# A change to a kernel

A Trainium2 kernel in Tile for eight cores. Each change is traced through the code before it is run; then its result is given, and at the end why.

## The inputs

From the reference program:

~~~python
D_MODEL = 1024
BATCH = 1
SEQ = 1024
DEPTH = 1
HEAD_DIM = 64
N_Q_HEADS = 8
N_KV_HEADS = 2
Q_PER_KV = N_Q_HEADS // N_KV_HEADS
ATTN_WIDTH = N_Q_HEADS * HEAD_DIM
KV_WIDTH = N_KV_HEADS * HEAD_DIM
WINDOW = 128
BLOCK = 128
N_BUCKETS = 32
MAX_DISTANCE = 128
SSM_HEAD_DIM = 64
SSM_HEADS = 8
SSM_GROUPS = 2
HEADS_PER_GROUP = SSM_HEADS // SSM_GROUPS
SSM_WIDTH = SSM_HEADS * SSM_HEAD_DIM
D_STATE = 128
CONV_K = 4
CHUNK = 128
XBC_WIDTH = SSM_WIDTH + 2 * SSM_GROUPS * D_STATE
MIX_WIDTH = ATTN_WIDTH + SSM_WIDTH
IN_WIDTH = ATTN_WIDTH + 2 * KV_WIDTH + SSM_WIDTH + XBC_WIDTH + SSM_HEADS
D_FF = -(-8 * D_MODEL // (3 * 256)) * 256
EPS = 1e-6
kernel_name = "hymba_swa_sink_ssd_adaln_block"
_first_inputs = setup_float32
_narrow_inputs = setup_float32
~~~

The reference program's inputs, by name, type and shape, before any split over the cores:

~~~text
x: bfloat16 [1, 1024, 1024]
c: bfloat16 [1, 1024]
ada_w: bfloat16 [1, 1024, 6144]
ada_b: bfloat16 [1, 6144]
norm1: bfloat16 [1, 1024]
w_in: bfloat16 [1, 1024, 2312]
conv_w: bfloat16 [1, 4, 1024]
conv_b: bfloat16 [1, 1024]
dt_bias: bfloat16 [1, 8]
A_log: bfloat16 [1, 8]
D_skip: bfloat16 [1, 8]
sinks: bfloat16 [1, 8]
attn_out_norm: bfloat16 [1, 512]
ssm_out_norm: bfloat16 [1, 512]
w_o: bfloat16 [1, 1024, 1024]
norm2: bfloat16 [1, 1024]
w_gate_up: bfloat16 [1, 1024, 5632]
w_down: bfloat16 [1, 2816, 1024]
rel_bias: bfloat16 [32, 8]
final_norm: bfloat16 [1024]
~~~

## The kernel

This version passes the check below. Parts that the changes do not touch are left out, as marked.

~~~python
from contextlib import ExitStack
import ml_dtypes
import numpy as np
from concourse import bass, mybir
from concourse.libnrt import (
    TRN2_NUM_CORES_PER_NODE as NODE,
    PhysicalAddress,
    get_dma_mask_from_physical,
    logical_to_physical_core_id,
)
I32 = mybir.dt.int32
BF, F16, F32 = mybir.dt.bfloat16, mybir.dt.float16, mybir.dt.float32
F = mybir.ActivationFunctionType
A = mybir.AluOpType
AX = mybir.AxisListType.X
EPS = 1e-6
NEG = -1.0e30
ALL8 = ("core_a", "core_b", "hbm")
def input_shard_spec():
    return {
        "c": (None, ALL8),
        "ada_w": (None, ALL8, None),
# ... lines 23 to 31 left out
def _bucket(dist):
    n = np.maximum(dist, 0)
    large = 16 + (np.log(np.maximum(n, 1) / 16) / np.log(128 / 16) * 16).astype(np.int32)
    return np.where(n < 16, n, np.minimum(large, 31)).astype(np.int32)
def _consts():
# ... lines 37 to 51 left out
    for r in range(8):
        p = r // 2
        row = np.zeros(16, np.float32)
        row[0] = NEG if p == 0 else 0.0
        row[1] = 0.0 if p == 0 else 1.0
        for q in range(3):
            row[2 + q] = 1.0 if q < p else 0.0
            row[5 + q] = 0.0 if q < p else 1.0
        row[8 + 2 * p] = row[9 + 2 * p] = 1.0
        flags[r] = row
    return mats.astype(bf), onehot.astype(bf), flags
def _phys(lg, n4):
    return logical_to_physical_core_id(lg, n4, trn_type="TRN2")
def _arms(tc, engines):
    for arm in tc.SwitchCoreId(engines, n=4 * NODE):
        n4 = arm.node_id_4 & 1
        r = arm.logical % 8
        base = arm.logical % NODE - r
        me = arm.pa.phys
        def route(rank, base=base, n4=n4, me=me):
            to = _phys(base + rank, n4)
            pa = PhysicalAddress.from_phys(to)
            return dict(pid=pa.pnc, routing_id=pa.rid, dma_engine_mask=get_dma_mask_from_physical(me, to))
        def incoming(rank, base=base, n4=n4, me=me):
            return bin(get_dma_mask_from_physical(_phys(base + rank, n4), me)).count("1")
        yield r, route, incoming
def kernel(tc, ins, outs):
    nc = tc.nc
    V, S, G, T = nc.vector, nc.scalar, nc.gpsimd, nc.tensor
# ... lines 81 to 86 left out
    EXPLN, TANH = "natural_log_exp_and_others", "exp_and_others"
    ET = mybir.EngineType
    es = ExitStack()
    with es:
# ... lines 91 to 93 left out
        dp = es.enter_context(tc.tile_pool(name="dp", bufs=1, space=bass.MemoryType.DRAM))
        def ps(shape, dt=F32, name="ps"):
            return pp.tile(shape, dt, name=name, tag="b")
        def ct(shape, dt, name, tag=None):
            return cp.tile(shape, dt, name=name, tag=tag or name)
        def after(a, *bs):
            for b in bs:
                tc.add_manual_dep(
                    a.ins,
                    b.ins.name,
                    mybir.DependencyInfo(mybir.DependencyClass.Sync, mybir.DependencyReason.DATA),
                    reason="order",
                )
# ... lines 107 to 112 left out
        rx2 = ct([128, 2, 1024], BF, "rx2")
        gath = ct([128, 2, 3, 1024], BF, "gath")
        gs = ct([128, 3, 2], F32, "gs")
        cc = es.enter_context(
            tc.collective(
                replica_groups=[list(range(8))],
                shared_outs=[ag1[:], ag2[:], agA[:], agD[:], agT[:], rx[:], rx2[:], gath[:], gs[:]],
                sems=24,
            )
        )
        es.enter_context(tc.manual_schedule(engines={ET.PE, ET.Activation, ET.DVE, ET.Pool, ET.SP}))
        sems = list(cc.sems)
        sem = sems.pop
# ... lines 126 to 130 left out
        nc.scalar.dma_start(out=ada[:, 1024:2048], in_=ins["ada_w"][0, :, 1024:2048])
        queue = [nc.sync.dma_start(out=ada[:, 0:1024], in_=ins["ada_w"][0, :, 0:1024])]
        S.preload_act_table_set(EXPLN)
        relb = ct([33, 4], BF, "relb")
        V.memset(relb[:], 1.0)
# ... lines 136 to 138 left out
        def ld(dst, src, depth=2, gate=None):
            d = nc.sync.dma_start(out=dst, in_=src)
            if len(queue) >= depth:
                after(d, queue[-depth])
            if gate is not None:
                after(d, gate)
            queue.append(d)
        pid = nc.sync.partition_id()
        par = pid % 2
        p0 = pid // 2
        prA = ct([56, 128], BF, "prA")
        G.dma_start(out=prA[48:56, :], in_=row(ins["norm1"], 8))
# ... lines 151 to 156 left out
        ld(mats[:, 0:128], mats_d[:, 0:128], 8)
        nc.sync.dma_start(out=prA[0:48, :], in_=row(ins["ada_b"], 48))
        prB = ct([20, 128], BF, "prB")
        cwx = ins["conv_w"][0, :, bass.ds(gpar * 256, 256)].rearrange("k (u f) -> k u f", u=2)
        G.dma_start(out=prB[0:8, :], in_=cwx)
        cwb = ins["conv_w"][0].rearrange("k (s f) -> k s f", f=256)[:, 2:4, bass.ds(gpar * 128, 128)]
        G.dma_start(out=prB[8:16, :], in_=cwb)
        cbx = ins["conv_b"][0, bass.ds(gpar * 256, 256)].rearrange("(u f) -> u f", u=2)
        cbb = ins["conv_b"][0].rearrange("(s f) -> s f", f=256)[2:4, bass.ds(gpar * 128, 128)]
        G.dma_start(out=prB[16:18, :], in_=cbx)
        G.dma_start(out=prB[18:20, :], in_=cbb)
# ... lines 168 to 183 left out
        def rstd(dst, ms):
            n = ms.shape[-1]
            l = wk.tile([128, 4], F32, name="lnr")
            S.activation(l[:, 0:n], ms, F.Ln, bias=eps[:])
            S.activation(dst, l[:, 0:n], F.Exp, scale=-0.5)
        def rsq(dst, ms):
            G.tensor_tensor(dst, ms, nhalf[:, 0 : ms.shape[-1]], A.pow)
        def sum_eps(dst, src, wgt, scale=1.0):
            j_ = wk.tile([128, 256], BF, name="sj")
            V.tensor_tensor_reduce(j_[:, 0 : src.shape[-1]], src, wgt, scale, EPS, A.mult, A.add, dst)
        ce = ct([128, 1], F32, "ce")
        cond = ct([128, 1], F16, "cond")
        S.activation(ce[:], c_in[:], F.Exp, scale=-1.0)
        hrow = ct([1, 16], BF, "hrow")
        hnames = ("dt_bias", "A_log", "D_skip", "sinks")
        for n in range(2):
            nc.scalar.dma_start(out=hrow[:, 4 * n : 4 * n + 4], in_=ins[hnames[n]])
        V.tensor_scalar(ce[:], ce[:], 1.0, None, A.add)
        V.reciprocal(ce[:], ce[:])
        V.tensor_tensor(cond[:], ce[:], c_in[:], A.mult)
        kzf = kz[:].rearrange("p e f -> p (e f)")
        def warm(*ns):
            p_ = ps([128, 512], name="warm")
            for n in ns:
                T.matmul(p_[:, 0:n], kzf[:, 0:128], kzf[:, 0:n], start=True, stop=True)
# ... lines 209 to 220 left out
        cc.wait_inc(s_, n1, acquire=[ag1[:]])
        fb = ct([4, 384], BF, "fb")
        fdr = dp.tile([4, 384], BF, name="fdr")
# ... lines 224 to 227 left out
        def square_v(dst, src, acc, init=0.0):
            V.tensor_tensor_reduce(dst, src, src, 1.0 / 1024, init, A.mult, A.add, acc)
        square_v(sqv[:], xt[:, 2, :], ss[:, 2:3])
        V.tensor_copy(fb[:], pf[:])
        G.dma_start(out=fdr[:], in_=fb[:])
        id16 = ct([128, 128], F16, "id16")
        G.tensor_copy(id16[:], ident)
        bias = ct([128, 4, 256], BF, "bias")
        fd = fdr[:]
        win_ap = bass.AP(tensor=fd.tensor, offset=fd.offset + 1, ap=[[1, 128], [384, 4], [1, 256]])
# ... lines 238 to 243 left out
        flags = ct([128, 16], F32, "flags")
        nc.sync.dma_start(out=flags[:], in_=flags_d[bass.ds(pid, 1), :, :].rearrange("o p f -> (o p) f"))
        ld(wz[:, :, 256:260], win[:, :, bass.ds(par * 4 + 2304, 4)], 8)
        ld(wx[:, :, 256:384], win[:, :, bass.ds(par * 128 + 1792, 128)], 8)
        for n in range(2, 4):
            nc.sync.dma_start(out=hrow[:, 4 * n : 4 * n + 4], in_=ins[hnames[n]])
        ld(mats[:, 128:512], mats_d[:, 128:512], 4)
        ld(wq[:, :, 0:256], win[:, :, bass.ds(par * 256, 256)], 4)
        ld(wq[:, :, 256:320], win[:, :, bass.ds(par * 64 + 512, 64)], 4)
        ld(bias[:], win_ap, 4)
        ld(wx[:, :, 384:512], win[:, :, bass.ds(par * 128 + 2048, 128)], 3)
        ld(ada[:, 2048:4096], ins["ada_w"][0, :, 2048:4096], 3)
# ... lines 256 to 259 left out
        def load_mid(gate):
            ld(ada[:, 4096:6144], ins["ada_w"][0, :, 4096:6144], 3, gate=gate)
            nc.sync.dma_start(out=prC[0:2, :], in_=row(ins["attn_out_norm"], 2))
            nc.sync.dma_start(out=prC[2:4, :], in_=row(ins["ssm_out_norm"], 2))
            nc.sync.dma_start(out=prC[4:12, :], in_=row(ins["norm2"], 8))
            wo_parts = [(wo[:, f, :], wov[bass.ds(par * 256 + o, 128), :]) for f, o in ((1, 128), (0, 0), (3, 640), (2, 512))]
            late_loads.extend(wo_parts[0:2])
            load_wg0()
            for part in wo_parts[:1:-1]:
                ld(*part, 4)
# ... lines 270 to 276 left out
        for o, n in ((0, 256), (256, 256), (512, 512), (1024, 384)):
            c_ = slice(o, o + n)
            for ks in ((slice(0, 6), slice(6, 8)) if o == 256 else (slice(0, 8),)):
                late_loads.append((wg[:, ks, c_], wgu_in[:, ks, bass.ds(par * 1408 + o, n)]))
            late_loads.append((wu[:, :, c_], wgu_in[:, :, bass.ds(par * 1408 + 2816 + o, n)]))
        wg0 = late_loads.pop(0)
        load_wg0 = lambda: ld(*wg0, 4)
        late_loads.reverse()
        def load_more(n, gate=None, depth=2):
            for _ in range(min(n, len(late_loads))):
                dst, src = late_loads.pop()
                ld(dst, src, depth, gate=gate)
                gate = None
# ... lines 290 to 293 left out
        warm(512, 512, 256)
        S.activation(sq[:], xt[:, 1, :], F.Square, scale=1.0 / 32, accum_out=ss[:, 1:2])
        S.activation(sq[:], xt[:, 0, :], F.Square, scale=1.0 / 32, accum_out=ss[:, 0:1])
        pc = ct([128, 56], F32, "pc")
        V.tensor_copy(pc[:], ptp[:])
# ... lines 299 to 301 left out
        def taps(u, e=V):
            for k in range(5):
                c_ = 16 + u if k == 4 else 2 * k + u if u < 2 else 6 + 2 * k + u
                e.tensor_scalar(diag[:, 4 * k + u, :], ident, pcb[:, c_ : c_ + 1], 0.5, A.mult, A.mult)
        mod = ct([128, 48], F32, "mod")
        a1 = ct([128, 8], F32, "a1")
        V.tensor_reduce(mod[:, 0:16], ag1[:].rearrange("p r j -> p j r"), AX, A.add)
        V.tensor_tensor(mod[:, 0:16], mod[:, 0:16], pc[:, 0:16], A.add)
        rstd(rs[:], ss[:, 0:3])
        dgx = ct([128, 3, 128], F16, "dgx")
        for t in (1, 2):
            V.tensor_scalar(dgx[:, t, :], ident, rs[:, t : t + 1], None, A.mult)
        S.activation(dgx[:, 0, :], ident, F.Copy, scale=rs[:, 0:1])
        V.scalar_tensor_tensor(a1[:], mod[:, 8:16], 1.0, pc[:, 48:56], A.add, A.mult)
        triuf = ct([128, 128], F32, "triuf")
        taps(0, G)
# ... lines 318 to 328 left out
        for k in range(8):
            if k % 2 == 0:
                V.tensor_scalar(hT[:, k, :], pxt[k][:], a1[:, k : k + 1], mod[:, k : k + 1], A.mult, A.add)
            else:
                S.activation(hT[:, k, :], pxt[k][:], F.Identity, bias=mod[:, k : k + 1], scale=a1[:, k : k + 1])
        def b2(ap):
            return ap.unsqueeze(1).to_broadcast([128, 2, 4])
        def jr(ap):
            return ap.rearrange("p (j r) -> p j r", r=4)
        def b64(ap, n=4):
            return ap.unsqueeze(2).to_broadcast([128, n, 64])
        def hv(ap):
            return ap.rearrange("p (r d) -> p r d", d=64)
# ... lines 342 to 344 left out
        def kproj_mm(k0, k1, a=0, b=256):
            if k0 == 0:
                pk[a] = ps([128, 256], name="pk")[:, 0 : b - a]
            for k in range(k0, k1):
                T.matmul(pk[a], wq[:, k, 256:384], hT[:, k, a:b], start=k == 0, stop=k == 7)
        def kproj_out(a=0, b=256):
            S.activation(kz[0:64, 0, a:b], pk[a][0:64, :], F.Copy)
            S.activation(kz[64:128, 1, a:b], pk[a][64:128, :], F.Copy)
        def qproj(j, us=(0, 1)):
            pq = at[j].setdefault("pq", {})
            for u in us:
                pq[u] = ps([128, 128], name="pq")
                for k in range(8):
                    T.matmul(
                        pq[u][:],
                        wq[:, k, u * 128 : u * 128 + 128],
                        hT[:, k, 128 + j * 128 : 256 + j * 128],
                        start=k == 0,
                        stop=k == 7,
                    )
        def qproj_out(j):
            pq = at[j]["pq"]
            for u in range(2):
                S.activation(qT[:, u, j * 128 : j * 128 + 128], pq[u][:], F.Copy, scale=0.125)
        bias0 = ct([128, 4, 256], BF, "bias0")
        sb = ct([128, 4, 256], F32, "sb")
        xbT = ct([128, 4, 264], F16, "xbT")
        px = {}
        def x_mm(u, k, a=0, b=259):
            T.matmul(px[u][:, a:b], wx[:, k, u * 128 : u * 128 + 128], hT[:, k, 125 + a : 125 + b], start=k == 0, stop=k == 7)
        def x_out(u, a=0, b=259, e=V):
            if a == 0:
                V.tensor_scalar(xbT[:, u, 0:3], px[u][:, 0:3], flags[:, 1:2], None, A.mult)
                a = 3
            if e is S:
                S.activation(xbT[:, u, a:b], px[u][:, a:b], F.Copy)
            else:
                V.tensor_copy(xbT[:, u, a:b], px[u][:, a:b])
        ya = ct([128, 2, 256], F16, "ya")
        ssA = ct([128, 2], F32, "ssA")
        def scores(j):
            a = at[j]
            a["nm"] = wk.tile([128, 4], F32, name="nm")
            a["esk"] = wk.tile([128, 4], F32, name="esk")
            a["rsum"] = wk.tile([128, 4], F32, name="rsum")
# ... lines 390 to 402 left out
        def rowmax_u(j, u, es=(0, 1)):
            a = at[j]
            for e in es:
                h = 2 * u + e
                b_ = (bias0, bias)[j][:, h, ::-1]
                V.tensor_tensor_reduce(
                    sb[:, h, :], a["s"][u][:, e, :], b_, -1.0, nsnk[:, h : h + 1], A.add, A.min, a["nm"][:, h : h + 1]
                )
        def rowmax_fin(j, u):
            a = at[j]
            h = slice(2 * u, 2 * u + 2)
            V.tensor_tensor(a["esk"][:, h], snk[:, h], a["nm"][:, h], A.add)
        def probs_u(j, u):
            rowmax_u(j, u)
            rowmax_fin(j, u)
            probs(j, 2 * u, 2 * u + 2)
        def probs(j, h0=0, h1=4):
            a = at[j]
            if h0 == 0:
                a["P"] = wk.tile([128, 4, 256], F16, name="Pm", tag="a")
            for h in range(h0, h1):
                S.activation(
                    a["P"][:, h, :],
                    sb[:, h, :],
                    F.Exp,
                    scale=-1.0,
                    bias=a["nm"][:, h : h + 1],
                    accum_out=a["rsum"][:, h : h + 1],
                )
            if h1 == 4:
                S.activation(a["esk"][:], a["esk"][:], F.Exp)
        def ptrans_u(j, u):
            a = at[j]
            p_ = ps([128, 4, 128], F16, "ppt")
            a["ppt", u] = p_
            for e in range(2):
                for s_ in range(2):
                    T.transpose(p_[:, 2 * e + s_, :], a["P"][:, 2 * u + e, s_ * 128 : s_ * 128 + 128], id16[:])
        def ptcopy_u(j, u):
            a = at[j]
            if u == 0:
                a["PT"] = wk.tile([128, 8, 128], F16, name="PT", tag="b")
                V.tensor_copy(a["PT"][:, 0:4, :], a["ppt", 0][:])
            else:
                S.activation(a["PT"][:, 4:8, :], a["ppt", 1][:], F.Copy)
        def ptrans(j):
            ptrans_u(j, 0)
            ptrans_u(j, 1)
        def denom(j):
            a = at[j]
            V.tensor_tensor(a["rsum"][:], a["rsum"][:], a["esk"][:], A.add)
            V.reciprocal(a["rsum"][:], a["rsum"][:])
        def ptcopy(j):
            ptcopy_u(j, 0)
            ptcopy_u(j, 1)
            denom(j)
        def pvalue(j):
            a = at[j]
            po = ps([128, 4, 64], name="po")
            for h in range(4):
                for s_ in range(2):
                    T.matmul(po[:, h, :], a["PT"][:, 2 * h + s_, :], vt[:, j + s_, :], start=s_ == 0, stop=s_ == 1)
            V.tensor_tensor(hv(ya[:, j, :]), po[:], b64(a["rsum"][:]), A.mult)
            sj = wk.tile([128, 256], BF, name="sj")
            at[j]["ss_ready"] = S.activation(sj[:], ya[:, j, :], F.Square, scale=512 ** -0.5, accum_out=ssA[:, j : j + 1])
            s_ = sem()
            n_ = cc.remote_dma_broadcast_einops(agA[:, j, :], ssA[:, j : j + 1], remote_sem=s_, repeat="R p f -> S p (R f)")
            cc.wait_inc(s_, n_, acquire=[agA[:, j, :]])
        ltd = ct([128, 2, 2, 4, 128], BF, "ltd")
        def decay_ops(j, ns, e=S):
            for n in ns:
                hl, r = n // 4, n % 4
                d = (dtA, dlo)[hl]
                sc = d[:, 4 * j + r : 4 * j + r + 1]
                if e is S:
                    S.activation(ltd[:, j, hl, r, :], triu, F.Copy, scale=sc)
                else:
                    e.tensor_scalar(ltd[:, j, hl, r, :], triu, sc, None, A.mult)
        xcT = ct([128, 4, 256], BF, "xcT")
        cv = {}
        def conv_mm(u, a=0, b=256):
            pcv = ps([128, 256], name="pcv")[:, 0 : b - a]
            cv[u] = pcv
            T.matmul(pcv, diag[:, 16 + u, :], ones16[:, a:b], start=True, stop=False)
            for k in (3, 2, 1, 0):
                T.matmul(pcv, diag[:, 4 * k + u, :], xbT[:, u, a + k : b + k], start=False, stop=k == 0)
        def conv_act(u, a=0, b=256):
            conv_act_s(u, a, b)
            conv_act_v(u, a, b)
        cth = {}
        def conv_act_s(u, a, b):
            cth[u] = wk.tile([128, 256], F32, name="th", tag="c")
            S.activation(cth[u][:, a:b], cv[u], F.Tanh)
        def conv_act_v(u, a, b):
            V.scalar_tensor_tensor(xcT[:, u, a:b], cth[u][:, a:b], 1.0, cv[u], A.add, A.mult)
        def mod2_send():
            pm2 = ps([128, 32], name="pm2")
            for j in range(32):
                at[0]["pm2"] = T.matmul(pm2[:, j : j + 1], ada[:, 2048 + j * 128 : 2176 + j * 128], cond[:], start=True, stop=True)
            m2 = ct([128, 32], F32, "m2")
            at[0]["m2"] = S.activation(m2[:], pm2[:], F.Copy)
            s_ = sem()
            n2 = cc.remote_dma_broadcast_einops(ag2[:], m2[:], remote_sem=s_, repeat="R p f -> S p R f")
            cc.wait_inc(s_, n2, acquire=[ag2[:]])
        g16 = ct([128, 32], F16, "g16")
        red = ct([128, 2, 32], F32, "red")
        def mod2_recv():
            V.tensor_reduce(red[:, 0, :], ag2[:].rearrange("p r j -> p j r"), AX, A.add)
            G.tensor_tensor(mod[:, 16:48], red[:, 0, :], pc[:, 16:48], A.add)
            G.tensor_copy(g16[:, 0:8], mod[:, 16:24])
        def mod2_rest():
            G.tensor_copy(g16[:, 24:32], mod[:, 24:32])
            G.tensor_scalar(red[:, 1, 0:8], mod[:, 32:40], 1.0, None, A.add)
            G.tensor_tensor(g16[:, 16:24], red[:, 1, 0:8], pcn[:, 4:12], A.mult)
            G.tensor_scalar(g16[:, 8:16], mod[:, 40:48], 0.5, None, A.mult)
        rows24 = ct([24, 128], F16, "rows24")
        gdr = dp.tile([8, 128], F16, name="gdr")
        def param_rows():
            pg = ps([24, 128], F16, name="psh")
            T.transpose(pg[:], g16[:, 8:32], id16[:])
            S.activation(rows24[:], pg[:], F.Copy)
        def load_gb1():
            nc.sync.dma_start(out=gdr[:], in_=rows24[0:8, :])
            gd = gdr[:]
            ld(gb[:, 1], bass.AP(tensor=gd.tensor, offset=gd.offset, ap=[[0, 128], [1, 1024]]))
        def spread_h(n, hf, dst, later=False):
            pg = ps([128, 512], name="pg")
            for j in range(4):
                c_ = n * 8 + hf * 4 + j
                T.matmul(
                    pg[:, j * 128 : j * 128 + 128],
                    g16[:, c_ : c_ + 1].to_broadcast([128, 128]),
                    id16[:],
                    start=True,
                    stop=True,
                )
            def copy():
                S.activation(dst[:, hf * 512 : hf * 512 + 512], pg[:], F.Copy)
# ... lines 541 to 548 left out
        def zproj(j, pz=None, ks=range(8)):
            if pz is None:
                pz = ps([128, 256], name="pz")
            for k in ks:
                T.matmul(pz[:, 0:256], hT[:, k, 128 + j * 128 : 256 + j * 128], wz[:, k, 0:256], start=k == 0, stop=k == 7)
            return pz
        def zsilu(j, src):
            zsilu_s(j, src)
            zsilu_v(j, src)
        def zsilu_s(j, src):
            at[j]["zth"] = wk.tile([128, 256], F16, name="zth")
            S.activation(at[j]["zth"][:], src, F.Tanh, scale=0.5)
        def zsilu_v(j, src):
            th = at[j]["zth"]
            V.scalar_tensor_tensor(zs[:, j, :], th[:], 1.0, src, A.add, A.mult)
        mid = ct([128, 3, 1024], BF, "mid", "wd")
        W = mid[:, 0].rearrange("p (j r f) -> p j r f", j=2, r=4)
        mst = mid[:, 1:3].rearrange("p j f -> p (j f)")[:, 0:1536].rearrange("p (j q f) -> p j q f", j=2, q=3)
        def ssd_mats_mm(j):
            pb = ps([128, 4, 128], name="pb")
            for hl in range(2):
                T.matmul(
                    pb[:].rearrange("p r f -> p (r f)"),
                    slow,
                    ltd[:, j, hl].rearrange("p r f -> p (r f)"),
                    start=hl == 0,
                    stop=hl == 1,
                )
            return pb
        def ssd_mats_exp(j, pb):
            L = wk.tile([128, 4, 128], BF, name="L", tag="b")
            S.activation(L[:], pb[:], F.Exp)
            at[j]["L"] = L
        def ssd_mats(j):
            ssd_mats_exp(j, ssd_mats_mm(j))
        def ssd_cb(j):
            cs = slice(j * 128, j * 128 + 128)
            pcb_ = ps([128, 128], name="pcb")
            T.matmul(pcb_[:], xcT[:, 2, cs], xcT[:, 3, cs], start=True, stop=True)
            at[j]["cb"] = pcb_
        def ssd_cbm(j):
            cbm = wk.tile([128, 128], BF, name="cbm")
            at[j]["cbm"] = cbm
            V.tensor_tensor(cbm[:], at[j]["cb"][:], triu, A.mult)
        def ssd_w(j):
            cbm = at[j]["cbm"]
            V.tensor_tensor(W[:, j], at[j]["L"][:], cbm[:].unsqueeze(1).to_broadcast([128, 4, 128]), A.mult)
        def ssd_y(j):
            py = ps([128, 256], name="py")
            for r in range(4):
                o = slice(r * 64, r * 64 + 64)
                T.matmul(py[:, o], W[:, j, r, :], xdt[:, j, o], start=True, stop=False)
                T.matmul(py[:, o], dI[:, r, :], xr[:, j, o], start=False, stop=True)
            at[j]["py"] = py
        wts = ct([128, 2, 3, 4], F32, "wts")
        De = ct([128, 3, 4], F32, "De")
        agDq = agD[:].rearrange("p (q g) f -> p q g f", g=2)
        fl4 = lambda c_: flags[:, c_ : c_ + 3].unsqueeze(2).to_broadcast([128, 3, 4])
        def carry_weights():
            G.tensor_tensor(De[:], agDq[:, 0:3, bass.ds(gpar, 1), :].rearrange("p q g f -> p q (g f)"), fl4(2), A.mult)
            G.tensor_tensor(De[:], De[:], fl4(5), A.add)
            G.tensor_copy(wts[:, 0], fl4(2))
            G.tensor_tensor(wts[:, 0, 1, :], wts[:, 0, 1, :], De[:, 2, :], A.mult)
            G.tensor_tensor(De[:, 1, :], De[:, 1, :], De[:, 2, :], A.mult)
            G.tensor_tensor(wts[:, 0, 0, :], wts[:, 0, 0, :], De[:, 1, :], A.mult)
            G.tensor_tensor(wts[:, 1], wts[:, 0], cd[:, 0, :].unsqueeze(1).to_broadcast([128, 3, 4]), A.mult)
        yT = ct([128, 2, 4, 128], BF, "yT")
        agTq = agT[:].rearrange("p (q g) f -> p q g f", g=2)
        def carry(j, e=V):
            m_ = mst[:, j].rearrange("p q (r d) -> p q r d", d=64)
            src = agTq[:, 0:3, bass.ds(vpar if e is V else gpar, 1), :].rearrange("p q g (r d) -> p q (g r) d", d=64)
            e.tensor_tensor(m_, src, wts[:, j].unsqueeze(3).to_broadcast([128, 3, 4, 64]), A.mult)
        def state_out(j, terms=range(4)):
            cs = slice(j * 128, j * 128 + 128)
            if 0 in terms:
                at[j]["pyo"] = ps([128, 256], name="pyo")
            pyo = at[j]["pyo"]
            for n in terms:
                if n < 3:
                    T.matmul(pyo[:], xcT[:, 3, cs], mst[:, j, n, :], start=n == 0, stop=n == 2 and j == 0)
                elif j:
                    T.matmul(pyo[:], xcT[:, 3, cs], S0[:], start=False, stop=True)
        def mix_pre(j):
            yc = wk.tile([128, 256], F32, name="yc", tag="c")
            at[j]["yc"] = yc
            V.tensor_tensor(hv(yc[:]), hv(at[j]["pyo"][:]), b64(ecd[:, 4 * j : 4 * j + 4]), A.mult)
        def mix_gate(j):
            yg = wk.tile([128, 256], BF, name="yg")
            at[j]["yg"] = yg
            V.tensor_tensor(yg[:], at[j]["py"][:], at[j]["yc"][:], A.add)
            V.tensor_tensor(yg[:], yg[:], zs[:, j, :], A.mult)
        def attn_stat(j):
            ra = wk.tile([128, 1], F32, name="ra")
            at[j]["ra"] = ra
            sum_eps(ra[:], agA[:, j, :], flags[:, 8:16])
            rsq(ra[:], ra[:])
        def attn_dg(j):
            ra = at[j]["ra"]
            dg = wk.tile([128, 128], F16, name="dg")
            V.tensor_scalar(dg[:], id16[:], ra[:], None, A.mult)
            at[j]["dg"] = dg
        def mix_norm(j, between=None):
            yg = at[j]["yg"]
            rr = wk.tile([128, 1], F32, name="rr")
            sum_eps(rr[:], yg[:], yg[:], 1.0 / 1024)
            rsq(rr[:], rr[:])
            if between is not None:
                between()
            yn = wk.tile([128, 256], F16, name="yns")
            V.tensor_scalar(yn[:], yg[:], rr[:], None, A.mult)
            at[j]["yn"] = yn
        def mix_stat(j):
            yg = at[j]["yg"]
            rab = wk.tile([128, 2], F32, name="rab")
            at[j]["rab"] = rab
            sum_eps(rab[:, 1:2], yg[:], yg[:], 1.0 / 1024)
            sum_eps(rab[:, 0:1], agA[:, j, :], flags[:, 8:16])
            rsq(rab[:], rab[:])
        def mix_apply(j):
            yg, rab = at[j]["yg"], at[j]["rab"]
            yn = wk.tile([128, 256], F16, name="yns")
            V.tensor_scalar(yn[:], yg[:], rab[:, 1:2], None, A.mult)
            at[j]["yn"] = yn
            dg = wk.tile([128, 128], F16, name="dg")
            V.tensor_scalar(dg[:], id16[:], rab[:, 0:1], None, A.mult)
            at[j]["dg"] = dg
        def mix_alloc(j):
            at[j]["pt"] = ps([128, 2, 128], F16, "pty"), ps([128, 2, 128], name="pty")
        def mix_t(j):
            yn, dg = at[j]["yn"], at[j]["dg"]
            pt, pt2 = at[j]["pt"]
            for u in range(2):
                T.transpose(pt[:, u, :], yn[:, u * 128 : u * 128 + 128], id16[:])
            for u in range(2):
                T.matmul(pt2[:, u, :], ya[:, j, u * 128 : u * 128 + 128], dg[:], start=True, stop=True)
            for u in range(2):
                V.tensor_scalar(yT[:, j, 2 + u, :], pt[:, u, :], pcn[:, 2 + u : 3 + u], None, A.mult)
            for u in range(2):
                S.activation(yT[:, j, u, :], pt2[:, u, :], F.Copy, scale=pcn[:, u : u + 1])
        tx_ready, pw_done = {}, {}
        PARTS = [[(0, 512), (512, 768), (768, 1024)], [(0, 512), (512, 1024)]]
        def w_out_part(j, n):
            lo, hi = PARTS[j][n]
            p_ = ps([128, 512], name="pw")
            v = p_[:, 0 : hi - lo]
            for f in (2, 3, 0, 1):
                mm = T.matmul(v, yT[:, j, f, :], wo[:, f, lo:hi], start=f == 2, stop=f == 1)
            pw_done[j, n] = mm
            tx_ready[j, n] = V.tensor_tensor(tx[j][:, lo:hi], v, gb[:, 0, lo:hi], A.mult)
            return p_
        def swap(dst, src, cuts):
            ss_ = [sem() for _ in cuts]
            for r, route, incoming in _arms(tc, [ET.Pool]):
                to = route(r ^ 1)
                for s_, (a, b) in zip(ss_, cuts):
                    cc.remote_dma(dst[:, a:b], src[:, a:b], remote_sem=s_, **to)
            for s_, (a, b) in zip(ss_, cuts):
                cc.wait_inc(s_, 16, acquire=[dst[:, a:b]], expected_ns=2000)
# ... lines 707 to 710 left out
        HALVES = [(0, 512), (512, 1024)]
        CUTS = [(0, 256), (256, 512), (512, 896), (896, 1024)]
        def add_own(dst, a, b, lo, hi, e=V):
            e.tensor_tensor(dst[:, lo:hi], a[:, lo:hi], b[:, lo:hi], A.add)
        def shift_start(j):
            fin[j]["pt"] = []
            for hf in range(2):
                pt = ps([128, 4, 128], name="pth")
                if j == 0 and hf:
                    pick = ident[0:24, 20:24].unsqueeze(2).to_broadcast([24, 4, 128])
                    T.matmul(pt[:], rows24[:], pick, start=True, stop=False)
                fin[j]["pt"].append(pt)
        hs = [slice(0, 512), slice(512, 1024)]
        def ffn_in(j, between=None):
            s2 = wk.tile([128, 3], F32, name="s2")
            x1a = wk.tile([128, 1024], BF, name="x1a", tag="a")
            fin[j]["x1a"] = x1a
            r1 = wk.tile([128, 1], F32, name="r1f")
            fin[j]["r1"] = r1
            n_ = 3
            sqs = [[(0, 512)], [(512, 640)], [(640, 1024)]] if j == 0 else [[(0, 512)], [(512, 640), (640, 1024)]]
            m = 0
            for (lo, hi), parts in zip(PARTS[j], sqs):
                V.tensor_tensor(x1[:, j, lo:hi], xs[j][:, lo:hi], rx[:, j, lo:hi], A.add)
                for a, b in parts:
                    acc = s2[:, m : m + 1]
                    m += 1
                    if m < 3:
                        S.activation(sq[:, a:b], x1[:, j, a:b], F.Square, scale=1.0 / 32, accum_out=acc)
                    else:
                        square_v(sq[:, a:b], x1[:, j, a:b], acc)
            if between is not None:
                between()
            if j == 0:
                conv_act_v(3, 128, 256)
            sum_eps(r1[:], s2[:, 0:n_], onesf[:, 0:n_])
            for h_ in hs:
                V.tensor_tensor(x1a[:, h_], x1[:, j, h_], a2b[:, h_], A.mult)
            rsq(r1[:], r1[:])
        def ffn_dg(j):
            dg = wk.tile([128, 128], F16, name="dg")
            V.tensor_scalar(dg[:], id16[:], fin[j]["r1"][:], None, A.mult)
            fin[j]["dg"] = dg
        def ffn_in2(j):
            dg, x1a = fin[j]["dg"], fin[j]["x1a"]
            rows = slice(j * 128, j * 128 + 128)
            for hf in range(2):
                pt = fin[j]["pt"][hf]
                for k_ in range(4):
                    c_ = slice((hf * 4 + k_) * 128, (hf * 4 + k_) * 128 + 128)
                    own = j == 1 or hf == 0
                    T.matmul(pt[:, k_, :], x1a[:, c_], dg[:], start=own, stop=own or k_ == 3)
                if not hf:
                    for k_ in (0, 2):
                        sh = mod[:, 24 + k_ : 26 + k_].unsqueeze(2).to_broadcast([128, 2, 128])
                        V.tensor_tensor(h2T[:, k_ : k_ + 2, rows], pt[:, k_ : k_ + 2, :], sh, A.add)
                elif j:
                    for k_ in range(4):
                        S.activation(h2T[:, 4 + k_, rows], pt[:, k_, :], F.Identity, bias=mod[:, 28 + k_ : 29 + k_])
                else:
                    for k_ in (0, 2):
                        S.activation(h2T[:, 4 + k_ : 6 + k_, rows], pt[:, k_ : k_ + 2, :], F.Copy)
        up = {}
        def up_mm(j, i0, between=None):
            rows = slice(j * 128, j * 128 + 128)
            pgu = ps([128, 2, 2, 128], name="pgu")
            up[j, i0] = pgu
            n = min(2, 11 - i0)
            for w_, wt in ((0, wg), (1, wu)):
                if w_ and between is not None:
                    between()
                for i in range(n):
                    for k in (0, 1, 4, 5, 2, 3, 6, 7):
                        T.matmul(
                            pgu[:, w_, i, :],
                            wt[:, k, (i0 + i) * 128 : (i0 + i) * 128 + 128],
                            h2T[:, k, rows],
                            start=k == 0,
                            stop=k == 7,
                        )
        def up_act(j, i0):
            rows = slice(j * 128, j * 128 + 128)
            n = min(2, 11 - i0)
            pgu = up[j, i0]
            sg = wk.tile([128, 2, 128], F32, name="sg", tag="c")
            S.activation(sg[:, 0:n, :], pgu[:, 0, 0:n, :], F.Tanh, scale=0.5)
            V.scalar_tensor_tensor(sg[:, 0:n, :], sg[:, 0:n, :], 1.0, pgu[:, 0, 0:n, :], A.add, A.mult)
            V.tensor_tensor(actT[:, i0 : i0 + n, rows], sg[:, 0:n, :], pgu[:, 1, 0:n, :], A.mult)
        def ffn_up(j, i0):
            up_mm(j, i0)
            up_act(j, i0)
        pdn = {}
        def ffn_down_mm(j, a, b):
            p_ = ps([128, 512], name="pd")
            pdn[a] = p_
            for f in range(11):
                T.matmul(p_[:, 0 : b - a], actT[:, f, j * 128 : j * 128 + 128], wd[:, f, a:b], start=f == 0, stop=f == 10)
        def ffn_down_out(j, a, b):
            V.tensor_tensor(td[:, j, a:b], pdn[a][:, 0 : b - a], gb[:, 1, a:b], A.mult)
        def ffn_down(j, a, b):
            ffn_down_mm(j, a, b)
            ffn_down_out(j, a, b)
        def down0_mm(f0, f1):
            for f in range(f0, f1):
                for hf in range(2):
                    T.matmul(down0[hf][:], actT[:, f, 0:128], wd[:, f, hs[hf]], start=f == 0, stop=f == 10)
        def down0_out():
            for hf in range(2):
                V.tensor_tensor(td[:, 0, hs[hf]], down0[hf][:], gb[:, 1, hs[hf]], A.mult)
        def final_start(j, cuts):
            fin[j]["s2"] = wk.tile([128, 4], F32, name="s2")
            fin[j]["xf"] = wk.tile([128, 1024], BF, name="xf", tag="a")
        def final_sum(j, cuts, n, init=0.0):
            a, b = cuts[n]
            V.tensor_tensor(x1[:, j, a:b], x1[:, j, a:b], rx2[:, j, a:b], A.add)
            acc = fin[j]["s2"][:, n : n + 1]
            if b - a < 256:
                square_v(sq[:, a:b], x1[:, j, a:b], acc, init)
            else:
                S.activation(sq[:, a:b], x1[:, j, a:b], F.Square, scale=1.0 / 32, accum_out=acc)
        def final_scale(j, cuts, n):
            a, b = cuts[n]
            V.tensor_tensor(fin[j]["xf"][:, a:b], x1[:, j, a:b], fnb[:, a:b], A.mult)
        def final(j, cuts):
            n = len(cuts)
            r1 = wk.tile([128, 1], F32, name="r1f")
            if j:
                s2 = fin[j]["s2"]
                S.activation(r1[:], s2[:, 2:3], F.Ln, bias=s2[:, 3:4])
                S.activation(r1[:], r1[:], F.Exp, scale=-0.5)
            else:
                sum_eps(r1[:], fin[j]["s2"][:, 0:n], onesf[:, 0:n])
                rsq(r1[:], r1[:])
            for n_, o in enumerate((vpar * 512, 512 - vpar * 512)):
                V.tensor_scalar(yo[:, j, n_, :], fin[j]["xf"][:, bass.ds(o, 512)], r1[:], None, A.mult)
        ov = out[0].rearrange("(p t q) d -> t q p d", p=4, t=2, q=128)
        def gather(j):
            ss_ = [sem() for _ in range(3)]
            for r, route, incoming in _arms(tc, [ET.Pool, ET.SP]):
                p_, g_ = r // 2, r % 2
                if p_:
                    dst = gath[:, j, p_ - 1, g_ * 512 : g_ * 512 + 512]
                    cc.remote_dma(dst, yo[:, j, 0, :], remote_sem=ss_[p_ - 1], **route(0))
                if r == 0:
                    nc.sync.dma_start(out=ov[j, :, 0], in_=yo[:, j].rearrange("p h f -> p (h f)"))
                    for q, s_ in enumerate(ss_):
                        n_ = incoming(2 * q + 2) + incoming(2 * q + 3)
                        cc.wait_inc(s_, n_, acquire=[gath[:, j, q]])
                        nc.sync.dma_start(out=ov[j, :, q + 1], in_=gath[:, j, q])
        last = {}
        def last_send(side, lo, hi):
            if not last:
                last["sems"] = [sem() for _ in range(3)]
            for r, route, incoming in _arms(tc, [ET.Pool]):
                p_, g_ = r // 2, r % 2
                if p_ and g_ == side:
                    cc.remote_dma(
                        gath[:, 1, p_ - 1, lo:hi], fin[1]["xf"][:, lo:hi], remote_sem=last["sems"][p_ - 1], **route(0)
                    )
        def last_stat():
            for r, route, incoming in _arms(tc, [ET.Pool]):
                p_, g_ = r // 2, r % 2
                if p_ and g_ == 0:
                    cc.remote_dma(gs[:, p_ - 1, :], fin[1]["s2"][:, 2:4], remote_sem=last["sems"][p_ - 1], **route(0))
        def last_out():
            lr = ct([128, 3], F32, "lr")
            for r, route, incoming in _arms(tc, [ET.Pool, ET.Activation, ET.DVE, ET.SP]):
                if r == 0:
                    nc.sync.dma_start(out=ov[1, :, 0], in_=yo[:, 1].rearrange("p h f -> p (h f)"))
                    for q in range(3):
                        n_ = 2 * incoming(2 * q + 2) + 2 * incoming(2 * q + 3)
                        cc.wait_inc(last["sems"][q], n_, acquire=[gath[:, 1, q], gs[:, q]])
                        l_ = lr[:, q : q + 1]
                        S.activation(l_, gs[:, q, 0:1], F.Ln, bias=gs[:, q, 1:2])
                        S.activation(l_, l_, F.Exp, scale=-0.5)
                        V.tensor_scalar(gath[:, 1, q], gath[:, 1, q], l_, None, A.mult)
                        nc.sync.dma_start(out=ov[1, :, q + 1], in_=gath[:, 1, q])
        pdt = ps([128, 8], name="pdt")
        for u in range(2):
            px[u] = ps([128, 259], name="px")
        def dt_mm(k):
            for j in range(2):
                T.matmul(
                    pdt[:, 4 * j : 4 * j + 4],
                    hT[:, k, 128 + j * 128 : 256 + j * 128],
                    wz[:, k, 256:260],
                    start=k == 0 and j == 0,
                    stop=k == 7 and j == 1,
                )
        phb = ps([128, 16], name="phb")
        hb = ct([128, 16], F32, "hb")
        steps = [dt_mm, lambda k: x_mm(0, k), lambda k: x_mm(1, k)]
        for s_ in range(8):
            for a, step in enumerate(steps):
                for k in range(8):
                    if max(a, k) == s_:
                        step(k)
            if s_ == 5:
                T.matmul(phb[:], ones1[:], hrow[:], start=True, stop=True)
        V.tensor_copy(hb[:], phb[:])
        dtb, alg, dsk, snk = (hb[:, 4 * n : 4 * n + 4] for n in range(4))
        nsnk = ct([128, 4], F32, "nsnk")
        ea = ct([128, 4], F32, "ea")
        S.activation(ea[:], alg, F.Exp)
        px[2] = ps([128, 259], name="px")
        for k in range(8):
            x_mm(2, k)
        dtr = ct([128, 8], F32, "dtr")
        V.tensor_tensor(jr(dtr[:]), jr(pdt[:]), b2(dtb), A.add)
        ax = ct([128, 8], F32, "ax")
        V.scalar_tensor_tensor(ax[:], dtr[:], -1.0, dtr[:], A.mult, A.max)
        S.activation(ax[:], ax[:], F.Exp, scale=-1.0)
        x_out(0)
        S.activation(ax[:], ax[:], F.Ln, bias=1.0)
        S.preload_act_table_set(TANH)
        x_out(1)
        dt_ = ct([128, 8], F32, "dt_")
        V.scalar_tensor_tensor(dt_[:], dtr[:], 0.0, ax[:], A.max, A.add)
        dtA = ct([128, 8], F32, "dtA")
        V.scalar_tensor_tensor(jr(dtA[:]), jr(dt_[:]), -1.0, b2(ea[:]), A.mult, A.mult)
        conv_mm(0)
        pa = ps([128, 16], name="pa")
        T.matmul(pa[:, 0:8], triuf[:], dtA[:], start=True, stop=True)
        T.matmul(pa[:, 8:16], onesf[:], dtA[:], start=True, stop=True)
        x_out(2)
        acs = ct([128, 16], F32, "acs")
        V.tensor_copy(acs[:], pa[:])
        dec = ct([128, 12], F32, "dec")
        V.tensor_tensor(dec[:, 4:12], acs[:, 8:16], acs[:, 0:8], A.subtract)
        V.tensor_tensor(dec[:, 0:4], dec[:, 4:8], acs[:, 12:16], A.add)
        conv_mm(1)
        ecd = ct([128, 16], F32, "ecd")
        S.activation(ecd[:], acs[:], F.Exp)
        cd = jr(ecd[:, 8:16])
        conv_act(0)
        Dp = ct([128, 4], F32, "Dp")
        V.tensor_tensor(Dp[:], cd[:, 0, :], cd[:, 1, :], A.mult)
        s_ = sem()
        nD = cc.remote_dma_broadcast_einops(agD[:], Dp[:], remote_sem=s_, repeat="R p f -> S p R f")
        cc.wait_inc(s_, nD, acquire=[agD[:]])
        S.activation(dec[:], dec[:], F.Exp)
        V.tensor_copy(wq[:, :, 320:384], wq[:, :, 256:320])
        conv_mm(2)
        conv_act(1)
        dtd = ct([128, 12], F32, "dtd")
        V.tensor_tensor(dtd[:, 0:4], dec[:, 0:4], dt_[:, 0:4], A.mult)
        V.tensor_tensor(dtd[:, 4:8], dec[:, 8:12], dt_[:, 4:8], A.mult)
        conv_act(2)
        dI = ct([128, 4, 128], BF, "dI")
        for r in range(4):
            S.activation(dI[:, r, :], ident, F.Copy, scale=dsk[:, r : r + 1])
        dbf = ct([128, 8], BF, "dbf")
        dlo = ct([128, 8], F32, "dlo")
        V.tensor_copy(dbf[:], dtA[:])
        V.tensor_tensor(dlo[:], dtA[:], dbf[:], A.subtract)
        G.tensor_copy(bias0[:, :, 0:128], bias[:, :, 0:128])
        taps(3, G)
        decay_ops(0, (0, 1, 2, 3), G)
        ptx = ps([128, 2, 256], BF, "ptx")
        def ptx_t(u):
            for j in range(2):
                T.transpose(ptx[:, j, u * 128 : u * 128 + 128], xcT[:, u, j * 128 : j * 128 + 128], ident)
        ptx_t(0)
        kproj_mm(0, 4)
        ptx_t(1)
        px_v = hv(ptx[:].rearrange("p j f -> p (j f)"))
        V.tensor_tensor(hv(flat2(xdec[:, 0:2, :])), px_v, b64(dtd[:, 0:8], 8), A.mult)
        V.tensor_tensor(hv(flat2(xdt)), px_v, b64(dt_[:], 8), A.mult)
        kproj_mm(4, 8)
        ptB = ps([128, 2, 128], BF, "ptB")
        for j in range(2):
            T.transpose(ptB[:, j, :], xcT[:, 2, j * 128 : j * 128 + 128], ident)
        S.activation(Br, ptB[:], F.Copy)
        qproj(0, (0,))
        pT = ps([128, 256], name="pT")
        for j in range(2):
            T.matmul(pT[:], Br[:, j, :], xdec[:, j, :], start=j == 0, stop=j == 1)
        Tm = ct([128, 256], BF, "Tm")
        Tm_ready = V.tensor_copy(Tm[:], pT[:])
        s_ = sem()
        nT = cc.remote_dma_broadcast_einops(agT[:], Tm[:], remote_sem=s_, repeat="R p f -> S p R f")
        cc.wait_inc(s_, nT, acquire=[agT[:]])
# ... lines 993 to 1000 left out
        V.tensor_scalar(nsnk[:], snk, -1.0, None, A.mult)
        V.tensor_scalar(bias0[:, :, 128:256], bias[:, :, 128:256], flags[:, 0:1], None, A.add)
        decay_ops(0, (4, 5), S)
        decay_ops(0, (6, 7), V)
# ... lines 1005 to 1014 left out
        W = mid[:, 0].rearrange("p (j r f) -> p j r f", j=2, r=4)
# ... lines 1016 to 1018 left out
        def vproj(t0, t1):
            pv = ps([128, 3, 64], name="pv")[:, t0:t1, :]
            for t in range(t0, t1):
                for k in range(8):
                    T.matmul(pv[:, t - t0, :], hT[:, k, t * 128 : t * 128 + 128], wv[:, k, :], start=k == 0, stop=k == 7)
            return pv
# ... lines 1025 to 1079 left out
        V.tensor_tensor(hv(xdec[:, 2, :]), hv(xr[:, 0, :]), b64(dtd[:, 8:12]), A.mult)
        spread_h(0, 0, gb[:, 0])
        spread_h(0, 1, gb[:, 0])
        ssd_mats_exp(1, pb)
        w_out_part(0, 0)
        w_out_part(0, 1)
        w_out_part(0, 2)
        spread_h(2, 0, a2b)
        spread_h(2, 1, a2b)
        param_rows()
        conv_mm(3, 128, 256)
        conv_act_s(3, 128, 256)
        pz1 = zproj(1)
        swap(rx[:, 0], tx[0], PARTS[0])
        load_more(99, pw_done[0, 2], 8)
        add_own(xs[0], xt[:, 1], tx[0], *PARTS[0][2], G)
        for lo, hi in PARTS[0][0:2]:
            add_own(xs[0], xt[:, 1], tx[0], lo, hi)
        h2T = ct([128, 8, 256], F16, "h2T", "wq")
        actT = ct([128, 11, 256], BF, "actT", "hT")
        def copies():
            zsilu_s(1, pz1[:])
        S0 = ct([128, 256], BF, "S0")
        def s0():
            pS = ps([128, 256], name="pS")
            T.matmul(pS[:], Br[:, 0, :], xdec[:, 2, :], start=True, stop=True)
            S.activation(S0[:], pS[:], F.Copy)
            copies()
        ffn_in(0, s0)
        scores(1)
        shift_start(0)
        ssd_cb(1)
        state_out(1, (0, 1))
        ffn_dg(0)
        zsilu_v(1, pz1[:])
        ffn_in2(0)
        state_out(1, (2, 3))
        rowmax_u(1, 0)
        rowmax_fin(1, 0)
        rowmax_u(1, 1)
        rowmax_fin(1, 1)
        probs(1)
        up_mm(0, 0)
        ssd_cbm(1)
        ssd_w(1)
        up_act(0, 0)
        up_mm(0, 2)
        up_act(0, 2)
        ssd_y(1)
        wd = ct([128, 11, 1024], BF, "wd")
        def load_wd(f, n, gate=None):
            ld(wd[:, f : f + n, :], wdv[:, f : f + n, :], gate=gate)
        ptrans(1)
        ptcopy(1)
        up_mm(0, 4, lambda: pvalue(1))
        mix_pre(1)
        mix_gate(1)
        load_wd(0, 3, at[1]["ss_ready"])
        load_wd(3, 3)
        load_wd(6, 2)
        mix_norm(1)
        up_act(0, 4)
        up_mm(0, 6)
        attn_stat(1)
        up_act(0, 6)
        attn_dg(1)
        up_mm(0, 8)
        mix_alloc(1)
        mix_t(1)
        up_act(0, 8)
        up_mm(0, 10)
        for n in range(2):
            if n == 0:
                up_act(0, 10)
            w_out_part(1, n)
        load_wd(8, 1, pw_done[1, 1])
        load_wd(9, 2, tx_ready[1, 1])
        load_gb1()
        ld(fnb[:], bass.AP(tensor=fn_ap.tensor, offset=fn_ap.offset, ap=[[0, 128], [1, 1024]]))
        swap(rx[:, 1], tx[1], PARTS[1])
        for lo, hi in HALVES:
            add_own(xs[1], xt[:, 2], tx[1], lo, hi)
        down0 = [ps([128, 512], name="pd") for _ in range(2)]
        down0_mm(0, 9)
        ffn_in(1)
        shift_start(1)
        ffn_dg(1)
        ffn_in2(1)
        down0_mm(9, 11)
        down0_out()
        swap(rx2[:, 0], td[:, 0], HALVES)
        ffn_up(1, 0)
        for lo, hi in HALVES:
            add_own(x1[:, 0], x1[:, 0], td[:, 0], lo, hi)
        ffn_up(1, 2)
        final_start(0, HALVES)
        final_sum(0, HALVES, 0)
        final_sum(0, HALVES, 1)
        final_scale(0, HALVES, 0)
        final_scale(0, HALVES, 1)
        ffn_up(1, 4)
        final(0, HALVES)
        gather(0)
        for i0 in (6, 8, 10):
            ffn_up(1, i0)
        S.preload_act_table_set(EXPLN)
        final_start(1, CUTS)
        ffn_down(1, *CUTS[0])
        ffn_down(1, *CUTS[1])
        swap(rx2[:, 1], td[:, 1], CUTS[0:2])
        for n in range(2):
            add_own(x1[:, 1], x1[:, 1], td[:, 1], *CUTS[n])
        ffn_down_mm(1, *CUTS[2])
        for n in range(2):
            final_sum(1, CUTS, n)
        final_scale(1, [(0, 512)], 0)
        last_send(0, 0, 512)
        ffn_down_out(1, *CUTS[2])
        add_own(x1[:, 1], x1[:, 1], td[:, 1], *CUTS[2])
        ffn_down(1, *CUTS[3])
        swap(rx2[:, 1], td[:, 1], CUTS[2:4])
        add_own(x1[:, 1], x1[:, 1], td[:, 1], *CUTS[3])
        s01 = wk.tile([128, 1], F32, name="ra")
        sum_eps(s01[:], fin[1]["s2"][:, 0:2], onesf[:, 0:2])
        final_sum(1, CUTS, 2)
        final_scale(1, CUTS, 2)
        last_send(1, *CUTS[2])
        final_sum(1, CUTS, 3, s01[:])
        last_stat()
        final_scale(1, CUTS, 3)
        last_send(1, *CUTS[3])
        final(1, CUTS)
        last_out()
~~~

## The check

Each version is built for the chip and then run in the instruction-level simulator with its race detector on. The run must end, and the outputs must be finite and agree with the reference within bounds. A version can fail by a data race, a semaphore race, a deadlock, NaN or inf, wrong values, a read of memory that it has not written, or a refusal by the build. The simulator fills memory that was never written with NaN and refuses most reads of bytes that still belong to an earlier tile. Tile gives a tile its slot at its first write; tiles of one tag take their slots in the order in which the code first writes them, while other ready work may be reordered; a deadlock over slots is found when the kernel is built.

## Change 1, to the kernel above

~~~diff
--- before.py
+++ after.py
@@ -836,8 +836,7 @@
             r1 = wk.tile([128, 1], F32, name="r1f")
             if j:
                 s2 = fin[j]["s2"]
-                S.activation(r1[:], s2[:, 2:3], F.Ln, bias=s2[:, 3:4])
-                S.activation(r1[:], r1[:], F.Exp, scale=-0.5)
+                G.tensor_scalar(r1[:], s2[:, 2:3], s2[:, 3:4], -0.5, A.add, A.pow)
             else:
                 sum_eps(r1[:], fin[j]["s2"][:, 0:n], onesf[:, 0:n])
                 rsq(r1[:], r1[:])
@@ -874,17 +873,18 @@
                     cc.remote_dma(gs[:, p_ - 1, :], fin[1]["s2"][:, 2:4], remote_sem=last["sems"][p_ - 1], **route(0))
         def last_out():
             lr = ct([128, 3], F32, "lr")
-            for r, route, incoming in _arms(tc, [ET.Pool, ET.Activation, ET.DVE, ET.SP]):
+            for r, route, incoming in _arms(tc, [ET.Pool, ET.DVE, ET.SP]):
                 if r == 0:
                     nc.sync.dma_start(out=ov[1, :, 0], in_=yo[:, 1].rearrange("p h f -> p (h f)"))
                     for q in range(3):
                         n_ = 2 * incoming(2 * q + 2) + 2 * incoming(2 * q + 3)
                         cc.wait_inc(last["sems"][q], n_, acquire=[gath[:, 1, q], gs[:, q]])
                         l_ = lr[:, q : q + 1]
-                        S.activation(l_, gs[:, q, 0:1], F.Ln, bias=gs[:, q, 1:2])
-                        S.activation(l_, l_, F.Exp, scale=-0.5)
-                        V.tensor_scalar(gath[:, 1, q], gath[:, 1, q], l_, None, A.mult)
-                        nc.sync.dma_start(out=ov[1, :, q + 1], in_=gath[:, 1, q])
+                        G.tensor_scalar(l_, gs[:, q, 0:1], gs[:, q, 1:2], -0.5, A.add, A.pow)
+                        for lo in (0, 512) if q == 0 else (0,):
+                            c_ = slice(lo, 512 if q == 0 and lo == 0 else 1024)
+                            V.tensor_scalar(gath[:, 1, q, c_], gath[:, 1, q, c_], l_, None, A.mult)
+                            nc.sync.dma_start(out=ov[1, :, q + 1, c_], in_=gath[:, 1, q, c_])
         pdt = ps([128, 8], name="pdt")
         for u in range(2):
             px[u] = ps([128, 259], name="px")
@@ -1182,7 +1182,6 @@
         gather(0)
         for i0 in (6, 8, 10):
             ffn_up(1, i0)
-        S.preload_act_table_set(EXPLN)
         final_start(1, CUTS)
         ffn_down(1, *CUTS[0])
         ffn_down(1, *CUTS[1])
~~~

### Trace

1. The diff, hunk by hunk.
 - `final`, branch `if j`: two Activation instructions into `r1` (tag `r1f`, [128,1] F32) become one `G.tensor_scalar` that reads `s2[:, 2:3]` and `s2[:, 3:4]`.
 - `last_out`, arm list: `ET.Activation` leaves `_arms`.
 - `last_out`, per-q statistics: two Activation instructions into `lr[:, q:q+1]` become one `G.tensor_scalar` on `gs[:, q, 0:1]` and `gs[:, q, 1:2]`.
 - `last_out`, scale and store: for q == 0 the scale of `gath[:, 1, 0]` and its store are cut into column ranges.
 - Tail: `S.preload_act_table_set(EXPLN)` before `final_start(1, CUTS)` goes.

2. `final`, the arithmetic. Before: Ln(s2_2 + s2_3), then Exp at scale -0.5, so (s2_2 + s2_3)^-0.5. After: `s2[:, 2:3]` add `s2[:, 3:4]`, then pow -0.5. Is the epsilon still inside? `sum_eps(s01[:], fin[1]["s2"][:, 0:2], onesf[:, 0:2])` starts from EPS and adds columns 0 and 1. `final_sum(1, CUTS, 3, s01[:])` has the cut (896, 1024), width 128 < 256, so `square_v` runs with init `s01` and writes column 3. `final_sum(1, CUTS, 2)` has width 384, so Activation Square writes column 2. The sum is the four parts plus EPS, positive, so the power is finite. Both forms give the same number up to rounding, and pow drops the table error of the two lookups.

3. `final`, legality. Can Pool execute it? All operands are SBUF F32 tiles (`s2`, `r1` from `wk`); no PSUM operand appears, which the Trainium skill's PSUM page forbids to GpSimd. The shape of the call, a [P,1] pointer first and an immediate second, already stands in `taps(0, G)`: `e.tensor_scalar(diag[...], ident, pcb[:, c_ : c_ + 1], 0.5, A.mult, A.mult)` on Pool. The pow operation already runs on Pool in `rsq`, through `G.tensor_tensor(..., A.pow)` with `nhalf` as exponent. The combination of pow with an immediate in `tensor_scalar` is new; the Trainium skill does not say anything against it, and each half has a printed example. This leaves a small residual doubt about the builder, not a finding.

4. `final`, ordering. Column 2 comes from Activation, column 3 from DVE, both written in program text before `final(1, CUTS)`. Tile tracks these accesses and makes Pool wait on both producers. `r1` is then read by DVE in `V.tensor_scalar(yo[:, j, n_, :], ..., r1[:], None, A.mult)`, a tracked cross-engine read. Pool's preceding work is `last_stat()` and `last_send(1, *CUTS[3])`; the former only reads `s2[:, 2:4]`, so two readers meet and no write. The Pool instruction comes after the sends in the text, so it does not hold them back. A Pool-to-Pool read through SBUF does not occur here, since its inputs come from other engines.

5. The arm list. Does anything on Activation remain inside the arm? The body now issues `nc.sync.dma_start` (SP), `cc.wait_inc`, `G.tensor_scalar` (Pool) and `V.tensor_scalar` (DVE). These are exactly `[ET.Pool, ET.DVE, ET.SP]`. No `S.` line is left in it, so Activation has nothing to branch for. `V` and `G` both stay listed.

6. The semaphore counts. Is `n_ = 2 * incoming(2q+2) + 2 * incoming(2q+3)` still right? For q = 0 the senders are ranks 2 and 3. Rank 2 (g_ = 0) sends `last_send(0, 0, 512)` and `last_stat`: two transfers. Rank 3 (g_ = 1) sends `CUTS[2]` (512, 896) and `CUTS[3]` (896, 1024): two. The same for q = 1 (ranks 4, 5) and q = 2 (ranks 6, 7). No send changed, so the full count means all six-column pieces, both `gath` halves and the `gs` pair, have arrived.

7. The new reader of `gs`. Who makes Pool wait for remote bytes? `cc.wait_inc(last["sems"][q], n_, acquire=[gath[:, 1, q], gs[:, q]])` names `gs[:, q]` and `gath[:, 1, q]` and stands before both readers. `gs[:, q, 0:1]` and `gs[:, q, 1:2]` lie within the acquired slice; the dependency is on that slice, whatever engine reads it. The wait is on rank 0 only, and the senders' Pool queues have issued all their sends before reaching `last_out`, where their arm body is empty. Rank 0 sends nothing in `last_send` or `last_stat` because `p_` is 0. No circle of waits arises.

8. The values in `lr`. `gs` holds the sender's `s2[:, 2:4]`, including EPS, as step 2 showed. Both ranks of a pair sum the same row, and rank 2q+2 supplies the statistic. Column q of `lr` is written once by Pool and read by DVE; q = 0, 1, 2 use distinct columns of a [128,3] tile. No slot is reused.

9. The column split. The loop parses as `for lo in ((0, 512) if q == 0 else (0,))`. q = 0, lo = 0: `slice(0, 512)`. q = 0, lo = 512: the condition `lo == 0` is false, so `slice(512, 1024)`. q = 1, lo = 0: `slice(0, 1024)`; q = 2 the same. Every column is scaled once and stored once. Could the second in-place scale touch bytes the first store is still reading? Ranges 0:512 and 512:1024 are disjoint. Each store follows its own scale on another engine, a tracked dependency. The destination `ov[1, :, q + 1, c_]` indexes the four dims t, q, p, d: t = 1, p whole, q + 1, columns `c_`; the former line left d whole. The source is [128, 512], and so is the destination.

10. The removed preload. Which Activation functions run after it? `final_sum` uses Square for cuts of width 256 and 384; Ln and Exp in `final` and `last_out` are gone. The final `up_act` calls stand before the removed preload and use Tanh, so that set is still active. Does Square sit in that set? The Trainium skill's activation page says cheap functions fill every set, and Square under that set already runs in `ffn_in` after `S.preload_act_table_set(TANH)`. No Exp of another set follows, so nothing reads a wrong table.

11. Weighing. No step ended in a fault. The riskiest new access is Pool's read of `gs[:, q]`, written by a remote core; it is closed by the `acquire=[gath[:, 1, q], gs[:, q]]` in the wait before it, with counts that match the sends. The residual risk is the builder's view of pow with an immediate in a Pool `tensor_scalar`. The forecast is a pass.

Verdict before the run: it passes the check (chance of passing: 88 in 100).

### Result

The version was refused by the build.

~~~text
AssertionError: tensor_scalar on nc.gpsimd: op0=add and op1=pow must each be one of bypass, add, subtract, mult, max, min, is_equal, is_gt, is_ge, is_le, is_lt, the Pool engine's TENSOR_SCALAR op set (neuron-cc: NCC_IXCG966 "Instruction engine check failed (Pool)"; a bit-vector op pair is a Vector-engine-only form there, NCC_IBIR766). not_equal and the bit-vector ops run on nc.vector.tensor_scalar; divide, pow, mod and abs_max on neither engine's tensor_scalar
~~~

## Trying a fix

The message refuses a Pool `tensor_scalar` with op0=add and op1=pow: pow is outside that instruction's op set on Pool, and Vector's `tensor_scalar` lacks it too. The change wrote this pair in `final` and again in `last_out`. `final(0, HALVES)` takes the other branch, so the call `final(1, CUTS)` meets it first, before `last_out()`. Step 3 took `taps(0, G)`, a mult/mult pair, and the `tensor_tensor` pow of `rsq` as precedents, but neither covers this op. The repair must supply (a + b)^-0.5 on Pool without pow in `tensor_scalar`. A Pool `tensor_tensor` add followed by `rsq` does so, with forms already used. Moving to Vector's `tensor_scalar` would be refused, and returning to Ln and Exp would undo the change. Both places are mended.

~~~diff
--- before.py
+++ after.py
@@ -837,5 +837,6 @@
             if j:
                 s2 = fin[j]["s2"]
-                G.tensor_scalar(r1[:], s2[:, 2:3], s2[:, 3:4], -0.5, A.add, A.pow)
+                G.tensor_tensor(r1[:], s2[:, 2:3], s2[:, 3:4], A.add)
+                rsq(r1[:], r1[:])
             else:
                 sum_eps(r1[:], fin[j]["s2"][:, 0:n], onesf[:, 0:n])
@@ -881,5 +882,6 @@
                         cc.wait_inc(last["sems"][q], n_, acquire=[gath[:, 1, q], gs[:, q]])
                         l_ = lr[:, q : q + 1]
-                        G.tensor_scalar(l_, gs[:, q, 0:1], gs[:, q, 1:2], -0.5, A.add, A.pow)
+                        G.tensor_tensor(l_, gs[:, q, 0:1], gs[:, q, 1:2], A.add)
+                        rsq(l_, l_)
                         for lo in (0, 512) if q == 0 else (0,):
                             c_ = slice(lo, 512 if q == 0 and lo == 0 else 1024)
~~~

Both refused instructions become an add and a pow in `tensor_tensor`, as in `mod2_recv` and `rsq`. All operands are [128,1] F32 in SBUF, the in-place `rsq` form already runs, and no tile or count is added. Each pow reads its add's partitions, so the same cores do both. The refusal may have hidden a fault in the arm, where Pool now reads `gs` and the store is split, but the acquire and disjoint columns cover these. A pass is likely. Chance of passing: 88 in 100.

The patched version passed the check.

The run confirms that both Pool forms build and that the version passes the check, though it was not run on a chip. The patch cures the fault and keeps the power on Pool, at the price of two Pool instructions in place of one in `final` and in `last_out`. "Both refused instructions" says more than the message, which reports one instruction; the other has the same form and the same two ops. That `nhalf` is F32 in "All operands are [128,1] F32 in SBUF" is a guess at a left-out line.

## Why change 1 failed

The rule that decides is the build's own, and comes from the message: each op of a Pool `tensor_scalar` has to be in that instruction's list. Legality goes by instruction form, not by engine alone. Before the change these lines were safe because `final` and `last_out` took the power by Ln and Exp on Activation, while the power on Pool, in the printed lines, went only through `tensor_tensor` in `rsq`.

On a chip. The build refuses this version, so no program exists and nothing reaches a chip.

The trace in hindsight. Step 3 went wrong. It took two legal halves for a legal whole: "each half has a printed example". No printed `tensor_scalar` of the kernel before the change, on Pool or Vector, uses pow. There was a printed clue: `rsq` passes an exponent tile `nhalf` where an immediate -0.5 would be simpler. That pointed to the doubt without proving it, for the op list itself is only in the message. Step 3 named the doubt and called it "not a finding", and step 11 repeated it and set it aside. The patched version moves the power into the form that the kernel already used.

Step 6's "six-column pieces" is also wrong: per q there are four transfers, of widths 512, 384 and 128 into `gath` and 2 into `gs`. Step 9 names the dims of `ov` wrongly: in `ov[1, :, q + 1, c_]` the dim q (128 rows) is whole and the dim p takes the index `q + 1`. Its conclusion that the shapes agree still holds.

To carry over. When a change moves arithmetic into another instruction form, check each op against what that form allows on that engine; pow in Pool `tensor_tensor` says nothing about pow in `tensor_scalar`.
